# A change to a kernel

A Trainium2 kernel in raw Bass. Each change is traced through the code before it is run; then its result is given, and at the end why.

## The inputs

From the reference program:

~~~python
D_MODEL = 1024
BATCH = 1
SEQ = 256
DEPTH = 1
GRID_W = 64
MEM_LEN = 256
HG_HEADS = 8
HG_DIM = 128
HG_WIDTH = HG_HEADS * HG_DIM
HG_CHUNK = 64
NA_HEADS = 8
NA_DIM = 64
NA_WIDTH = NA_HEADS * NA_DIM
NA_KH = 8
NA_KW = 16
CA_HEADS = 4
CA_DIM = 128
CA_WIDTH = CA_HEADS * CA_DIM
N_BRANCH = 3
D_FF = 2816
CONV_W = 3
EPS = 1e-6
F_FLOOR = 1e-12
MASK_NEG = -1e30
IN_SIZES = (HG_WIDTH,) * 5 + (NA_WIDTH,) * 3 + (CA_WIDTH,) + (D_MODEL,) * N_BRANCH
IN_COLS = sum(IN_SIZES)
DEPTH_2 = 2
N_MIXERS = 2
N_RWKV_LAYERS = (DEPTH_2 + 1) // 2
N_GMLP_LAYERS = DEPTH_2 // 2
N_MEM = 256
RWKV_HEAD = 64
RWKV_HEADS = D_MODEL // RWKV_HEAD
LORA_DECAY = 64
LORA_AAA = 64
LORA_GATE = 160
GN_EPS = 64e-5
GMLP_CHUNK = 128
GMLP_WIDTH = 2 * D_MODEL
GMLP_GROUP_DIM = 128
GMLP_GROUPS = GMLP_WIDTH // GMLP_GROUP_DIM
XATTN_HEADS = 4
XATTN_HEAD_DIM = D_MODEL // XATTN_HEADS
RMS_EPS = 1e-6
_drawn_inputs = setup_inputs
def setup_inputs(seed=0):
    out = dict(first_inputs(seed))
    for name, value in second_inputs(seed + 1).items():
        if name != "x":
            out[name + "_2"] = value
    return out
def setup_inputs(seed=0):
    import zlib
    import numpy as np
    out = dict(_drawn_inputs(seed))
    spreads = {}
    factors = {'norm_mix': 3.487,
     'hg_gnorm': 4.847,
     'na_rpb': 3.557,
     'mem_norm': 8.0,
     'conv_b': 5.129,
     'mem_norm_2': 6.436,
     'xattn_norm_2': 8.0,
     'rwkv_w1_2': 4.467,
     'rwkv_w2_2': 4.595,
     'rwkv_k_k_2': 3.447,
     'rwkv_ln_b_2': 8.0,
     'gmlp_v_norm_2': 6.969,
     'ffn2_norm_2': 3.661,
     'gmlp_b_s_2': 2.883}
    for name, (base, spread) in spreads.items():
        noise = np.random.default_rng([zlib.crc32(name.encode()), seed]).standard_normal(out[name].shape)
        drawn = base * np.exp(spread * noise) if base else spread * noise
        out[name] = __import__('jax').numpy.asarray(drawn.astype(out[name].dtype))
    for name, factor in factors.items():
        out[name] = (out[name] * factor).astype(out[name].dtype)
    return out
~~~

## The kernel

This version passes the check below. Parts that the changes do not touch are left out, as marked.

~~~python
from contextlib import ExitStack
import numpy as np
import concourse.bass as bass
from concourse import mybir
F32 = mybir.dt.float32
F32R = mybir.dt.float32r
I32 = mybir.dt.int32
ALU = mybir.AluOpType
ACT = mybir.ActivationFunctionType
AX = mybir.AxisListType.X
P = 128
D = 1024
KT = D // P
T = 256
# ... lines 15 to 17 left out
FP = KT * T
HG_H, HG_D = 8, 128
NA_H, NA_D, NA_COLS, NA_WIN = 8, 64, 64, 16
CA_H, CA_D = 4, 128
XA_H, XA_D = 4, 256
RW_H, RW_D, CH = 16, 64, 64
NCH = T // CH
GM_W, GM_G = 2048, 16
# ... lines 26 to 36 left out
PARAMS = [
# ... lines 38 to 49 left out
CONSTS = ["ident", "flip", "ones", "head_ones"] + [f"pair{m}" for m in LEVELS] + [f"upper{m}" for m in LEVELS] + [
    "lower1", "strict", "incl", "causal"]
CCOL = {name: 128 * i for i, name in enumerate(CONSTS)}
C_RESET = 128 * len(CONSTS)
C_WINDOW = C_RESET + T
N_CONST = C_WINDOW + NA_COLS
SEGMENTS = [
    ("mem_k", 2, 2), ("mem_v", 2, 2), ("w_in", 40, 40), ("na_o", 4, 2), ("ca_o", 4, 2), ("hg_o", 4, 4),
# ... lines 58 to 62 left out
SEG, BLK = {}, {}
_seg = _blk = 0
for _name, _banks, _blocks in SEGMENTS:
    SEG[_name], BLK[_name] = _seg, _blk
# ... lines 67 to 69 left out
OPERAND = {n: i for i, n in enumerate(
    ["mem", "mix0", "hg", "merged", "ffn0", "ffn1", "rw0", "rw1", "rw2", "rw3", "rw4", "rw5", "lora", "rw_o", "mem2",
     "x0", "ffn2", "ffn3", "mix2", "gm0", "gm1", "x1", "ffn4"])}
RW_ORDER = [0, 1, "b0", "b1", 2, "b2", "b3", 3, "b4", "b5", 4, "b6", "b7", 5, "b8", "b9", "b10", "b11"]
NORM = {n: i for i, n in enumerate(
    ["mem", "mix0", "ffn0", "fin0", "ffn1", "mix1", "mem2", "x0", "ffn2", "ffn3", "mix2", "x1", "ffn4", "fin2"])}
LATE = ("ffn0", "ffn1", "x0", "ffn2", "ffn3", "x1", "ffn4")
PLAIN = {n: i for i, n in enumerate(n for n in NORM if n not in LATE)}
XUP = {n: i for i, n in enumerate(
# ... lines 79 to 85 stand in the diff
merged lora_mid lora_out rw_mix rw_act rw_kk2 rw_kksum rw_kkvar rw_bonus_in rw_bonus_sum rw_cum rw_exp rw_dec
rw_t rw_t_sb rw_m rw_m_sb rw_lm rw_y rw_y_sb rw_z rw_z_sb rw_rhs rw_rhs_sb rw_u rw_u_sb rw_ds rw_s rw_yt
rw_yt_sb rw_mean rw_cent rw_sq rw_var rw_varsb rw_std rw_out gm_vnorm gm_vstd gm_vout gm_mask gm_mix gm_mixed
""".split()
class Bag:
    pass
class Link:
    def __init__(self, eng, sem):
# ... lines 94 to 103 left out
def build(nc, a):
    ctx = ExitStack()
    with ctx:
# ... lines 107 to 109 left out
        def both(name, pages=1):
            at = -(-nc.sbuf_base // 32) * 32
            plain = sb(name, [P, pages * FP])
            split = [nc.alloc_sbuf_tensor_at(f"{name}_r{i}", [P, FP], F32R, offset=at + 4 * FP * i)[:, :]
                     for i in range(pages)]
            return plain, split
        t.x = sb("x", [P, FP])
        t.h, (t.h_r,) = both("h")
        t.sq, (t.sq_r,) = both("sq")
        t.work, (t.work_r,) = both("work")
# ... lines 120 to 122 left out
        t.pages, t.page_r = both("pages", N_PAGES)
        t.page = [t.pages[:, i * FP:(i + 1) * FP] for i in range(N_PAGES)]
        t.const = sb("const", [P, N_CONST])
# ... lines 126 to 157 left out
def load_program(sp, a, t, s):
    def load(n, slot, first=False):
# ... lines 160 to 163 left out
    sp.dma_start(t.const[:], a.consts).then_inc(s["consts_in"], 16)
# ... lines 165 to 167 left out
        load(n, n, first=True)
    sp.dma_start(t.x[:], a.x_t).then_inc(s["x_in"], 16)
    for row in range(T // NA_COLS):
        part = slice(NA_COLS * (1 - row % 2), NA_COLS * (2 - row % 2))
        dst = t.page[14 + row // 2][part, :].rearrange("p (h r c) -> p h r c", h=NA_H, r=4)
        for h in range(NA_H):
            sp.dma_start(dst[:, h], a.bias_window(h, row)).then_inc(s["bias_in"], 16)
# ... lines 175 to 180 left out
def tensor_program(pe, t, s):
# ... lines 182 to 191 left out
    def bank_free(n):
        if not isinstance(n, int) or n >= BANKS:
            pe.wait_ge(s["u_evac"], n - (BANKS - 1))
    def up_block(n, bank, b, act, name=None):
        bank_free(n)
        for hf in range(2):
            w = piece(b, hf)
            for kk in range(4):
                k = 4 * hf + kk
                operand_part(name, k)
                for j in range(2):
                    cols = slice(kk * 256 + j * P, kk * 256 + (j + 1) * P)
                    mm = split_mm(ps[:, bank, j * T:(j + 1) * T], [x[:, cols] for x in w],
# ... lines 205 to 207 left out
    def token_block(n, bank, b, act, name=None):
        bank_free(n)
        for hf in range(2):
            w = piece(b, hf)
            for kk in range(4):
                k = 4 * hf + kk
                operand_part(name, k)
                for tb in range(TB):
                    mm = split_mm(ps[:, bank, tb * 256:(tb + 1) * 256], [x[:, kk * 256:(kk + 1) * 256] for x in w],
# ... lines 217 to 224 stand in the diff
                for k in range(4):
                    mm = split_mm(ps[:, (SEG[seg] + n) % BANKS, j * T:(j + 1) * T],
                                  [x[:, k * 256 + j * P:k * 256 + (j + 1) * P] for x in w],
                                  [x[:, k * T:(k + 1) * T] for x in act], start=j == 0 and k == 0, stop=k == 3)
            mm.then_inc(s["piece_done"], 1)
    def project(seg, act, first=0, n=4, groups=1, token=False, name=None):
        n0, b0 = SEG[seg] + first, BLK[seg] + first
        body = token_block if token else up_block
        if groups > 1:
            with pe.Fori(0, groups) as i:
                for k in range(n):
                    body(i * n + (n0 + k), (n0 + k) % BANKS, At(i * n + (b0 + k), b0 + k), act)
            return
        for k in range(n):
            body(n0 + k, (n0 + k) % BANKS, b0 + k, act, None if k else name)
# ... lines 240 to 244 left out
    def norm_sum(name):
        for hf in range(2):
            pe.wait_ge(s["norm_part"], 2 * NORM[name] + hf + 1)
            mm = pe.matmul(ps[:, 4, 0:T], cst(t, "ones"), t.work[:, hf * T:(hf + 1) * T], start=hf == 0, stop=hf == 1)
        mm.then_inc(s["norm_sum"], 1)
    norm_parts = (t.sq_r, t.h_r)
    def ffn(f, seg, name):
        n, b = SEG[seg], BLK[seg]
# ... lines 253 to 264 left out
        pe.wait_ge(s["norm_var"], NORM[name] + 1)
        if f == 0:
            pe.wait_ge(s["zero_row"], 1)
# ... lines 268 to 280 left out
        for j in range(KT):
# ... lines 282 to 284 left out
            if j % 2:
                mm.then_inc(s["acc_done"], 1)
        pe.wait_ge(s["acc_done"], 4 * (f + 1))
        pe.sem_inc(s["piece_done"], 2)
    def attention(g0, heads, q, k, v, kcs, dcs, dst_rows, bias=None):
        def scores(g):
            h = g - g0
            if g >= 2:
                pe.wait_ge(s["att_exp"], g - 1)
            for qb in range(TB):
                if bias:
                    pe.matmul(ps[:, 4 + g % 2, qb * 256:(qb + 1) * 256], cst(t, "flip"), bias(h, qb),
                              start=True, stop=False, skip_group_check=True)
                for c in range(kcs):
                    mm = pe.matmul(ps[:, 4 + g % 2, qb * 256:(qb + 1) * 256], q(h, c)[:, qb * P:(qb + 1) * P],
                                   k(h, c), start=c == 0 and not bias, stop=c == kcs - 1, skip_group_check=bool(bias))
            mm.then_inc(s["att_scores"], 1)
        def turn(g):
            pe.wait_ge(s["att_prob"], g + 1)
            if g >= 1:
                pe.wait_ge(s["att_turned_sb"], g)
            for qb in range(TB):
                for mb in range(TB):
                    mm = pe.transpose(ps[:, 6, mb * 256 + qb * P:mb * 256 + (qb + 1) * P],
                                      att_buf(t, g)[:, qb * 256 + mb * P:qb * 256 + (mb + 1) * P], cst(t, "ident"))
            mm.then_inc(s["att_turned"], 1)
        def mix(g):
            h = g - g0
            pe.wait_ge(s["att_turned_sb"], g + 1)
            if g >= 1:
                pe.wait_ge(s["att_low"], g)
            for c in range(dcs):
                for mb in range(TB):
                    mm = pe.matmul(ps[dst_rows(h), 7, c * T:(c + 1) * T], v(h, c, mb),
                                   att_turned(t, g)[:, mb * T:(mb + 1) * T], start=mb == 0, stop=mb == TB - 1)
            mm.then_inc(s["att_out"], 1)
        scores(g0)
        for g in range(g0, g0 + heads):
            if g + 1 < g0 + heads:
                scores(g + 1)
            turn(g)
            mix(g)
    pe.wait_ge(s["consts_in"], 32)
    norm_sum("mem")
    mem_parts = (t.page_r[2], t.page_r[1])
    project("mem_k", mem_parts, n=2, name="mem")
    norm_sum("mix0")
    project("mem_v", mem_parts, n=2, token=True)
    project("w_in", norm_parts, name="mix0")
    project("w_in", norm_parts, first=4, token=True)
# ... lines 335 to 341 stand in the diff
    pr = lambda h: slice(NA_D * (h % 2), NA_D * (h % 2 + 1))
    attention(0, NA_H,
              lambda h, c: t.page[5][pr(h), h // 2 * T:(h // 2 + 1) * T],
              lambda h, c: t.page[5][pr(h), half + h // 2 * T:half + (h // 2 + 1) * T],
              lambda h, c, mb: t.page[6][:, mb * 512 + h * NA_D:mb * 512 + (h + 1) * NA_D],
              1, 1, pr, lambda h, qb: t.page[14 + qb][:, h * 256:(h + 1) * 256])
    whole = lambda h: slice(0, P)
    attention(NA_H, CA_H,
              lambda h, c: t.page[6][:, half + h * T:half + (h + 1) * T],
# ... lines 351 to 361 stand in the diff
        if level == "same":
            queries = t.page[0][:, hh * 1024:(hh + 1) * 1024]
        for j in range(8):
            h, b = j // 2, j % 2
            qb = 1 - b if level == 128 else b
            mm = pe.matmul(ps[:, 4 + 2 * (i % 2) + j // 4, (j % 4) * P:(j % 4 + 1) * P],
                           keys[:, h * T + b * P:h * T + (b + 1) * P], queries[:, h * T + qb * P:h * T + (qb + 1) * P],
                           start=True, stop=True)
        mm.then_inc(s["hg_sc"], 1)
    pe.wait_ge(s["hg_kept"], len(HG_STEPS))
    for h in range(HG_H):
# ... lines 373 to 377 left out
        if h % 2:
            mm.then_inc(s["hg_av"], 1)
    for q in range(4):
        pe.wait_ge(s["hg_sq"], q + 1)
        pe.matmul(ps[:, q, :], cst(t, "ones"), t.page[6][:, q * 512:(q + 1) * 512],
                  start=True, stop=True).then_inc(s["hg_var"], 1)
    project("hg_o", (t.page_r[6], t.page_r[5]), name="hg")
    project("w_out", (t.page_r[11], t.page_r[10]), name="merged")
    ffn(0, "ffn0", "ffn0")
    norm_sum("fin0")
    ffn(1, "ffn1", "ffn1")
    norm_sum("mix1")
    for i, seg in enumerate(("rw_r", "rw_k", "rw_v")):
        project(seg, mix_parts(t, i), name=f"rw{i}")
# ... lines 392 to 395 left out
    first = [[x[k // 4][:, (k % 4) * 256:(k % 4) * 256 + 256] for k in range(KT)] for x in (wh, wl)]
# ... lines 397 to 408 left out
    for which in range(3):
# ... lines 410 to 412 left out
        for j in range(KT):
            out = ps[:, 4 + j // 2, (j % 2) * T:(j % 2 + 1) * T]
            cols = slice(j * P, (j + 1) * P)
# ... lines 416 to 422 left out
        if which == 0:
            mm.then_inc(s["lora_mm"], 1)
        else:
            mm.then_inc(s["piece_done"], which)
    for q in range(4):
        pe.wait_ge(s["rw_kk2"], q + 1)
        if q == 0:
            pe.wait_ge(s["u_evac"], SEG["rw_o"])
# ... lines 431 to 465 left out
    def invert_y(c, lv):
        q, buf = inv_at(c, lv), inv_buf(t, c)
# ... lines 468 to 478 left out
    def invert_z(c, lv):
        q, buf, xt = inv_at(c, lv), inv_buf(t, c), inv_xt(t, c)
# ... lines 481 to 500 left out
        page = base[c // 4]
# ... lines 502 to 505 left out
    pe.wait_ge(s["rw_zero"], 1)
    for n_ in range(NCH):
# ... lines 508 to 524 left out
        for c in range(KT):
            for e in range(2):
                cols = slice(c * P + e * RW_D, c * P + (e + 1) * RW_D)
# ... lines 528 to 532 left out
        if n_ < NCH - 1:
            for c in range(KT):
                out = ps[:, c // 4, (c % 4) * P:(c % 4 + 1) * P]
                cols = slice(c * P, (c + 1) * P)
# ... lines 537 to 540 left out
        if n_ % 2:
            for c in range(KT):
                for e in range(2):
                    out = ps[e * RW_D:(e + 1) * RW_D, 4 + c // 2, (c % 2) * T + b * P:(c % 2) * T + (b + 1) * P]
                    cols = slice(c * P + e * RW_D, c * P + (e + 1) * RW_D)
# ... lines 546 to 564 left out
    def memory_attention(i, name):
# ... lines 566 to 568 left out
        pe.wait_ge(s["u_evac"], SEG[f"xq{i}"] + 4)
# ... lines 570 to 574 left out
        for k in range(4):
            n = SEG[f"xo{i}"] + k
            bank_free(n)
            for hf in range(2):
                w = piece(BLK[f"xo{i}"] + k, hf)
                for kk in range(4):
                    c = 4 * hf + kk
                    if k == 0 and c % 2 == 0:
                        pe.wait_ge(s["att_low"], NA_H + CA_H + XA_H * i + c // 2 + 1)
# ... lines 584 to 608 left out
    for q in range(4):
        n, b = SEG["gm_o"] + q, BLK["gm_o"] + 2 * q
        bank_free(n)
        for k4 in range(4):
            w = piece(b + k4 // 2, k4 % 2)
            for j in range(2):
                for kk in range(4):
# ... lines 616 to 618 left out
                    mm = split_mm(ps[:, n % BANKS, j * T:(j + 1) * T],
                                  [x[:, kk * 256 + j * P:kk * 256 + (j + 1) * P] for x in w],
                                  [t.page_r[first + k // KT][:, k % KT * T:(k % KT + 1) * T] for first in (10, 7)],
# ... lines 622 to 625 left out
    norm_sum("fin2")
class At:
    def __init__(self, number, first):
        self.number, self.first = number, first
# ... lines 630 to 633 left out
def block0(b):
    return b if isinstance(b, int) else b.first
def hidden_parts(t, k):
    return t.page_r[2][:, k * 512:(k + 1) * 512], t.work_r[:, k * 512:(k + 1) * 512]
def mix_parts(t, i):
# ... lines 639 to 645 stand in the diff
def att_turned(t, g):
    return t.page[13][:, 1024 + (g % 2) * 512:1024 + (g % 2 + 1) * 512]
def inv_at(c, lv):
    return c // 2 * 2 * (len(LEVELS) - 1) + 2 * lv + c % 2
def inv_buf(t, c):
    buf = t.sq[:, :] if c % 2 == 0 else t.work[:, :]
    parts = Bag()
    parts.lt, parts.lm, parts.x, parts.y = (buf[:, i:i + 512] for i in range(0, 2048, 512))
# ... lines 654 to 666 left out
def norm_table(t, s):
    x, h, seg = t.x[:, :], t.h[:, :], SEG
    up = lambda n, f: (s["x_up"], 4 * f + 2, 2)
# ... lines 670 to 690 left out
def scalar_program(act, a, t, s):
# ... lines 692 to 705 left out
    def highs(seg, first=0, n=4):
        for k in range(n):
            high(BLK[seg] + first + k)
    def operand_high(name, src, dst, ready, width=512):
        for q in range(4):
            c = slice(q * width, (q + 1) * width)
            ready(q)
            f(dst[:, c], src[:, c], ACT.Copy).then_inc(s["op_high"], 1)
    def norm_squares(name, dst):
        i = NORM[name]
        src, (sem, first, step), _, _ = norms[name]
        if i:
            act.wait_ge(s["norm_part"], 2 * i)
        for hf in range(2):
            act.wait_ge(sem, first + step * hf)
            c = slice(hf * 1024, (hf + 1) * 1024)
            f(dst[:, c], src[:, c], ACT.Square).then_inc(s["norm_sq"], 1)
    def norm_root(name):
        act.wait_ge(s["norm_var"], NORM[name] + 1)
        f(t.rstd[:], t.rstd[:], ACT.Sqrt).then_inc(s["norm_std"], 1)
        if name in OPERAND and name not in LATE:
            operand_high(name, norms[name][3], NORM_HIGH(t, name),
                         lambda q: act.wait_ge(s["norm_out"], KT * PLAIN[name] + 2 * (q + 1)))
# ... lines 729 to 731 left out
    def late_norm(name):
        src, (sem, first, step), gain, _ = norms[name]
        for q in range(4):
            act.wait_ge(sem, first + step // 2 * (q - 1))
            for k in (2 * q, 2 * q + 1):
                c = slice(k * T, (k + 1) * T)
                ins = f(t.sq_r[:, c], src[:, c], ACT.Copy, scale=par(t, gain[0], gain[1] + k))
            ins.then_inc(s["op_high"], 1)
        norm_squares(name, t.page[12])
    def take(n, bank, b, dst, func=ACT.Copy):
        act.wait_ge(s["piece_done"], b * 2 + 2)
        src = ps[:, bank, :]
        if len(dst.shape) == 3:
            src = src.rearrange("p (b c) -> p b c", b=dst.shape[1])
        f(dst, src, func).then_inc(s["u_evac"], 1)
    def take_run(seg, page, first=0, n=4, func=ACT.Copy):
        for k in range(n):
            high(BLK[seg] + first + k)
            take(SEG[seg] + first + k, (SEG[seg] + first + k) % BANKS, BLK[seg] + first + k,
                 page[:, k * 512:(k + 1) * 512], func)
    def take_groups(seg, page0, first, groups, func=ACT.Copy):
        n0, b0 = SEG[seg] + first, BLK[seg] + first
        with act.Fori(0, groups) as i:
            for k in range(4):
                b = At(i * 4 + (b0 + k), b0 + k)
                high(b)
                take(None, (n0 + k) % BANKS, b,
                     t.pages[:, bass.ds(i * FP + (page0 * FP + k * 512), 512)], func)
    def take_tokens(seg, region, width, first=0, n=4, func=ACT.Copy):
        for k in range(n):
# ... lines 762 to 768 stand in the diff
            if g >= 2:
                act.wait_ge(s["att_turned"], g - 1)
            for qb in range(TB):
                src = ps[:, 4 + g % 2, qb * 256:(qb + 1) * 256]
                ins = f(buf[:, qb * 256:(qb + 1) * 256], src, ACT.Exp, bias=t.stat[:, st + 2 + qb:st + 3 + qb],
                        scale=scale, accum_out=t.stat[:, st + 4 + qb:st + 5 + qb])
            ins.then_inc(s["att_exp"], 1)
        exp(g0)
        for g in range(g0, g0 + heads):
            if g + 1 < g0 + heads:
                exp(g + 1)
            act.wait_ge(s["att_turned"], g + 1)
            if g >= 2:
                act.wait_ge(s["att_out"], g - 1)
            f(att_turned(t, g), ps[:, 6, :], ACT.Copy).then_inc(s["att_turned_sb"], 1)
            act.wait_ge(s["att_out"], g + 1)
# ... lines 785 to 790 stand in the diff
    norm("mem")
    norm_squares("mix0", t.sq)
    act.wait_ge(s["lb_zero"], 1)
    f(t.lb[:, 16:32], t.lb[:, 0:16], ACT.Exp).then_inc(s["lb_exp"], 1)
    take_run("mem_k", t.page[10], n=2)
    norm_root("mix0")
    take_tokens("mem_v", t.page[10][:, 1024:2048], 512, n=2)
    take_run("w_in", t.page[0])
    take_tokens("w_in", t.page[1], D, first=4)
    take_groups("w_in", 2, 8, 4)
    take_tokens("w_in", t.page[6][:, 0:1024], 512, first=24, n=2)
    take_run("w_in", t.page[6][:, 1024:2048], first=26, n=2)
    act.wait_ge(s["u_evac"], SEG["w_in"] + 20)
# ... lines 804 to 828 stand in the diff
        f(t.page[5][:, c], ps[:, 4 + q, :], ACT.Copy, scale=HG_D ** -0.5).then_inc(s["hg_o"], 1)
        act.wait_ge(s["hg_o"], q + 1)
        f(t.page[6][:, c], t.page[5][:, c], ACT.Square).then_inc(s["hg_sq"], 1)
    for q in range(4):
        act.wait_ge(s["hg_varsb"], q + 1)
        f(t.page[2][:, q * 512:(q + 1) * 512], t.page[2][:, q * 512:(q + 1) * 512], ACT.Sqrt).then_inc(s["hg_std"], 1)
    operand_high("hg", t.page[5], t.page_r[6], lambda q: act.wait_ge(s["hg_out"], q + 1))
    highs("hg_o")
    operand_high("merged", t.page[10], t.page_r[11], lambda q: act.wait_ge(s["merged"], q + 1))
    highs("w_out")
    def hidden_high(fi, st, k):
        act.wait_ge(s["hidden_made"], st + (fi * FIT + 1))
        f(hidden_parts(t, k)[0], t.work[:, k * 512:(k + 1) * 512], ACT.Copy).then_inc(s["hidden_high"], 1)
# ... lines 842 to 849 left out
        def two_steps(i, first=False):
# ... lines 851 to 869 left out
    def conv_middle(st, tile, k, half):
        act.wait_ge(s["u_evac"], st * 2 + (SEG["ffn0"] + half + 1))
# ... lines 872 to 880 left out
    def conv_gate(st, tile, k, first):
        if not first:
            act.wait_ge(s["hidden_made"], st - 1)
# ... lines 884 to 892 left out
    def swiglu(fi, seg):
        def gate(st, tile, k, first):
# ... lines 895 to 911 left out
    act.wait_ge(s["inner_zero"], 1)
# ... lines 913 to 919 left out
    for which, name in ((0, "rwkv_w0_2"), (1, "rwkv_a0_2")):
        if which:
            act.wait_ge(s["piece_done"], 2 * BLK["lora"] + 4)
        else:
            act.wait_ge(s["lora_mm"], 1)
# ... lines 925 to 932 left out
    for q in range(4):
        c = slice(q * 512, (q + 1) * 512)
        act.wait_ge(s["rw_kk"], q + 1)
        f(t.sq[:, c], t.page[1][:, c], ACT.Square).then_inc(s["rw_kk2"], 1)
# ... lines 937 to 942 left out
    f(t.page[3], t.page[3], ACT.Exp, scale=-RATE).then_inc(s["rw_exp"], 1)
    f(t.page[4], t.page[2], ACT.Exp, scale=RATE).then_inc(s["rw_exp"], 1)
    f(t.page[10], t.page[2], ACT.Exp, scale=-RATE).then_inc(s["rw_exp"], 1)
    for q in range(12):
        dst = (t.page[1], t.page[2], t.page[4])[q // 4]
        b, half = q % 4 // 2, q % 2
        act.wait_ge(s["rw_t"], q + 1)
        f(dst[:, b * D + half * 512:b * D + (half + 1) * 512], ps[:, 4 + q % 4, :], ACT.Copy).then_inc(s["rw_t_sb"], 1)
# ... lines 951 to 955 left out
    for n_ in range(NCH):
        po = slice(CH * (n_ % 2), CH * (n_ % 2 + 1))
        act.wait_ge(s["rw_rhs"], n_ + 1)
        f(t.page[5][po, 512:1024], ps[po, 1, :], ACT.Copy, scale=-1.0).then_inc(s["rw_rhs_sb"], 1)
# ... lines 960 to 968 left out
    for q in range(4):
        c = slice(q * 512, (q + 1) * 512)
        act.wait_ge(s["rw_cent"], q + 1)
        f(t.sq[:, c], t.page[8][:, c], ACT.Square).then_inc(s["rw_sq"], 1)
# ... lines 973 to 976 left out
    operand_high("rw_o", t.page[7], t.page_r[10], lambda q: act.wait_ge(s["rw_out"], q + 1))
# ... lines 978 to 1002 left out
    act.wait_ge(s["u_evac"], SEG["gm_v"] + 8)
# ... lines 1004 to 1006 left out
    act.wait_ge(s["gm_vvar"], 1)
    f(t.stat[:, 18:20], t.stat[:, 18:20], ACT.Sqrt).then_inc(s["gm_vstd"], 1)
    for page in range(2):
# ... lines 1010 to 1015 left out
    act.wait_ge(s["norm_out"], KT * len(PLAIN))
    act.dma_start(a.out, t.h[:, :]).then_inc(s["out_done"], 16)
    act.wait_ge(s["out_done"], 16)
def vector_program(dve, t, s):
# ... lines 1020 to 1022 left out
    ts, tt, stt = dve.tensor_scalar, dve.tensor_tensor, dve.scalar_tensor_tensor
    def low(b):
        b0 = block0(b) + AHEAD
        if isinstance(b, int) and b0 >= N_BLK:
            return
        b = b + AHEAD
        for hf in range(2):
            i = (2 * b0 + hf) % PIECE_SLOTS
            dve.wait_ge(s["high_done"], b * 2 + (hf + 1))
            tt(t.wl[i][:], t.raw[b0 % 2][:, hf * 1024:(hf + 1) * 1024], t.wh[i][:].bitcast(F32),
               ALU.subtract).then_inc(s["low_done"], 1)
    def lows(seg, first=0, n=4):
        for k in range(n):
            low(BLK[seg] + first + k)
    def low_groups(seg, first, groups):
        with dve.Fori(0, groups) as i:
            for k in range(4):
                low(At(i * 4 + (BLK[seg] + first + k), BLK[seg] + first + k))
    def operand_low(name, src, high, dst, width=512):
        for q in range(4):
            c = slice(q * width, (q + 1) * width)
            dve.wait_ge(s["op_high"], 4 * OPERAND[name] + q + 1)
            tt(dst[:, c], src[:, c], high[:, c].bitcast(F32), ALU.subtract).then_inc(s["op_low"], 1)
    def norm_parts(name, squares):
        for hf in range(2):
            dve.wait_ge(s["norm_sq"], 2 * NORM[name] + hf + 1)
            dve.tensor_reduce(t.work[:, hf * T:(hf + 1) * T],
                              squares[:, hf * 1024:(hf + 1) * 1024].rearrange("p (k t) -> p t k", k=4), AX,
                              ALU.add).then_inc(s["norm_part"], 1)
    def norm_variance(name):
        dve.wait_ge(s["norm_sum"], NORM[name] + 1)
        link(ts(t.rstd[:], ps[:, 4, 0:T], 1.0 / D, EPS, ALU.mult, ALU.add))
        dve.reciprocal(t.rstd[:], t.rstd[:]).then_inc(s["norm_var"], 1)
    def norm_scale(name):
        norm_variance(name)
        src, _, gain, dst = norms[name]
        dve.wait_ge(s["norm_std"], NORM[name] + 1)
        for k in range(KT):
            c = slice(k * T, (k + 1) * T)
            stt(dst[:, c], src[:, c], par(t, gain[0], gain[1] + k), t.rstd[:],
                ALU.mult, ALU.mult).then_inc(s["norm_out"], 1)
        if name in OPERAND:
            operand_low(name, dst, NORM_HIGH(t, name), NORM_LOW(t, name))
    def norm(name):
        norm_parts(name, t.sq)
        norm_scale(name)
    def late_norm(name):
        src, _, gain, _ = norms[name]
        for q in range(4):
            dve.wait_ge(s["op_high"], 4 * OPERAND[name] + q + 1)
            for k in (2 * q, 2 * q + 1):
                c = slice(k * T, (k + 1) * T)
                ins = stt(t.h_r[:, c], src[:, c], par(t, gain[0], gain[1] + k), t.sq_r[:, c].bitcast(F32),
                          ALU.mult, ALU.subtract)
            ins.then_inc(s["op_low"], 1)
        norm_parts(name, t.page[12])
# ... lines 1079 to 1081 left out
    def residual(seg, first=0, n=4):
        for k in range(first, first + n):
            n_ = SEG[seg] + k
            low(BLK[seg] + k)
            dve.wait_ge(s["piece_done"], 2 * (BLK[seg] + k) + 2)
            c = slice(k * 512, (k + 1) * 512)
            tt(t.x[:, c], ps[:, n_ % BANKS, :], t.x[:, c], ALU.add).then_inc(s["u_evac"], 1)
    def ffn_residual(f_, scale):
        for q in range(4):
# ... lines 1091 to 1097 stand in the diff
            dve.wait_ge(s["att_scores"], g + 1)
            link(dve.tensor_reduce(t.stat[:, st:st + 2], src, AX, ALU.max))
            ts(t.stat[:, st + 2:st + 4], t.stat[:, st:st + 2], -scale, None,
               ALU.mult).then_inc(s["att_max"], 1)
        def low_out(g):
            lo, hi, high_, low_ = dst(g - g0)
            dve.wait_ge(s["att_high"], g + 1)
            tt(low_, ps[lo:hi, 7, 0:cols], high_.bitcast(F32), ALU.subtract).then_inc(s["att_low"], 1)
        pre(g0)
        for g in range(g0, g0 + heads):
            if g + 1 < g0 + heads:
                pre(g + 1)
            st, buf = (g % 2) * 8, att_buf(t, g)
            dve.wait_ge(s["att_exp"], g + 1)
            link(dve.reciprocal(t.stat[:, st + 6:st + 8], t.stat[:, st + 4:st + 6]))
            for qb in range(TB):
                c = slice(qb * 256, (qb + 1) * 256)
                ins = ts(buf[:, c], buf[:, c], t.stat[:, st + 6 + qb:st + 7 + qb], None, ALU.mult)
# ... lines 1116 to 1121 stand in the diff
    dve.wait_ge(s["consts_in"], 32)
    logits = par(t, "hg_lb_logits", 0, 16)
    tt(t.lb[:, 0:16], logits, logits, ALU.subtract).then_inc(s["lb_zero"], 1)
    norm("mem")
    dve.wait_ge(s["lb_exp"], 1)
# ... lines 1127 to 1130 left out
    link(ts(t.lb[:, 16:32], t.lb[:, 0:16], -1.0, 1.0, ALU.mult, ALU.add))
    norm_parts("mix0", t.sq)
    lows("mem_k", n=2)
    norm_scale("mix0")
    lows("mem_k", 2, 2)
# ... lines 1136 to 1142 stand in the diff
            c = slice(h * T, (h + 1) * T)
            ins = ts(fp[:, c], fp[:, c], t.lb[:, 16 + 8 * d + h:17 + 8 * d + h], t.lb[:, 8 * d + h:8 * d + h + 1],
# ... lines 1145 to 1180 stand in the diff
            dve.wait_ge(s["u_evac"], n + 1)
            if seg == "ca_o":
                link(tt(t.page[10][:, c], t.page[10][:, c], t.work[:, c], ALU.add))
    def expo(i):
        level, hh = HG_STEPS[i]
        if level == "same":
            return
        half = slice(hh * 1024, (hh + 1) * 1024)
        eg, eh = hg_buf(t, i)
        cf, cb = t.page[11][:, half], t.page[12][:, half]
        if i >= 2:
            dve.wait_ge(s["hg_sc"], i - 1)
        if level == 128:
            v = lambda ap: ap.rearrange("p (h c m) -> p h c m", h=4, c=NCH)
            cf, cb, eg, eh = v(cf), v(cb), v(eg), v(eh)
            tf = lambda c: cf[:, :, c, CH - 1:CH].broadcast_to([P, 4, CH])
            tb = lambda c: cb[:, :, c, 0:1].broadcast_to([P, 4, CH])
            tt(eg[:, :, 0], tf(0), cf[:, :, 0], ALU.subtract)
            tt(eg[:, :, 1], tf(1), cf[:, :, 1], ALU.subtract)
            tt(eg[:, :, 2], tb(2), cb[:, :, 2], ALU.subtract)
            link(tt(eg[:, :, 3], tb(3), cb[:, :, 3], ALU.subtract))
            tt(eg[:, :, 0], eg[:, :, 0], tf(1), ALU.add)
            tt(eg[:, :, 3], eg[:, :, 3], tb(2), ALU.add)
            tt(eh[:, :, 0], cb[:, :, 0], tb(1), ALU.add)
            dve.tensor_copy(eh[:, :, 1], cb[:, :, 1])
            dve.tensor_copy(eh[:, :, 2], cf[:, :, 2])
            tt(eh[:, :, 3], cf[:, :, 3], tf(2), ALU.add).then_inc(s["hg_expo"], 1)
            return
        v = lambda ap: ap.rearrange("p (g two m) -> p g two m", two=2, m=level)
        n = 1024 // (2 * level)
        cf, cb, eg, eh = v(cf), v(cb), v(eg), v(eh)
        lastf = cf[:, :, 0, level - 1:level].broadcast_to([P, n, level])
        firstb = cb[:, :, 1, 0:1].broadcast_to([P, n, level])
        tt(eg[:, :, 0], lastf, cf[:, :, 0], ALU.subtract)
        tt(eg[:, :, 1], firstb, cb[:, :, 1], ALU.subtract)
        if level == CH:
            dve.tensor_copy(eh[:, :, 0], cb[:, :, 0])
            dve.tensor_copy(eh[:, :, 1], cf[:, :, 1]).then_inc(s["hg_expo"], 1)
        else:
            tt(eh[:, :, 0], cb[:, :, 0], firstb, ALU.subtract)
            tt(eh[:, :, 1], cf[:, :, 1], lastf, ALU.subtract).then_inc(s["hg_expo"], 1)
    def decayed(i):
        level, hh = HG_STEPS[i]
        half = slice(hh * 1024, (hh + 1) * 1024)
# ... lines 1225 to 1238 stand in the diff
        bank = 4 + 2 * (i % 2)
        dve.wait_ge(s["hg_sc"], i + 1)
        if level in (64, 128):
            dst = t.page[14 if level == 64 else 15][:, half]
            dve.tensor_copy(dst.rearrange("p (a c) -> p a c", a=2), ps[:, bank:bank + 2, :]).then_inc(s["hg_kept"], 1)
        else:
            mask = cst(t, "ident" if level == "same" else f"pair{level}").bitcast(I32)
            dve.copy_predicated(t.page[14][:, half].rearrange("p (n c) -> p n c", n=8),
                                mask.unsqueeze(1).broadcast_to([P, 8, P]),
                                ps[:, bank:bank + 2, :].rearrange("p a (n c) -> p (a n) c", c=P)).then_inc(s["hg_kept"], 1)
    dve.wait_ge(s["hg_silu"], 2)
    expo(0)
    for i in range(len(HG_STEPS)):
        if i + 1 < len(HG_STEPS):
            expo(i + 1)
        decayed(i)
# ... lines 1255 to 1260 stand in the diff
        dve.wait_ge(s["hg_var"], q + 1)
        link(ts(t.page[2][:, c], ps[:, q, :], 1.0 / HG_D, EPS, ALU.mult, ALU.add))
        dve.reciprocal(t.page[2][:, c], t.page[2][:, c]).then_inc(s["hg_varsb"], 1)
    for q in range(4):
        c = slice(q * 512, (q + 1) * 512)
        dve.wait_ge(s["hg_std"], q + 1)
        link(tt(t.page[5][:, c], t.page[5][:, c], t.page[2][:, c], ALU.mult))
        stt(t.page[5][:, c], t.page[5][:, c], par(t, "hg_gnorm"), t.page[4][:, c],
            ALU.mult, ALU.mult).then_inc(s["hg_out"], 1)
    operand_low("hg", t.page[5], t.page_r[6], t.page_r[5])
    for k in range(4):
        n = SEG["hg_o"] + k
        c = slice(k * 512, (k + 1) * 512)
        low(BLK["hg_o"] + k)
        dve.wait_ge(s["piece_done"], 2 * (BLK["hg_o"] + k) + 2)
        tt(t.work[:, c], ps[:, n % BANKS, :], t.page[7][:, c], ALU.mult).then_inc(s["u_evac"], 1)
        dve.wait_ge(s["u_evac"], n + 1)
        tt(t.page[10][:, c], t.page[10][:, c], t.work[:, c], ALU.add).then_inc(s["merged"], 1)
    operand_low("merged", t.page[10], t.page_r[11], t.page_r[10])
    residual("w_out")
    def hidden(fi, st, k, make):
# ... lines 1282 to 1284 left out
        dve.wait_ge(s["hidden_high"], st + (fi * FIT + 1))
        high_, low_ = hidden_parts(t, k)
        tt(low_, t.work[:, k * 512:(k + 1) * 512], high_.bitcast(F32), ALU.subtract).then_inc(s["hidden_ready"], 1)
    def ffn(fi, seg, early, step, links):
# ... lines 1289 to 1292 left out
        dve.wait_ge(s["norm_std"], NORM[seg] + 1)
# ... lines 1294 to 1317 left out
    def conv_scale(st, k, half):
        dve.wait_ge(s["piece_done"], 2 * BLK["ffn0"] + 2 + 2 * half if isinstance(st, int) and st == 0
                    else st * 6 + (2 * BLK["ffn0"] + 2 * half))
        scaled(t.page[13][:, k * 1024 + half * 512:k * 1024 + (half + 1) * 512],
               ps[:, (SEG["ffn0"] + 2 * k + half) % BANKS, :].rearrange("p (n t) -> p n t", n=2),
               2).then_inc(s["u_evac"], 1)
    def conv_taps(st, tile, k, half):
        dve.wait_ge(s["conv_mid"], st * 2 + (half + 1))
# ... lines 1326 to 1334 left out
    def conv_step(st, tile, k):
# ... lines 1336 to 1340 left out
        hidden(0, st, k, lambda out: tt(out, t.page[k][:, 0:512], t.page[k][:, 512:1024],
                                        ALU.mult).then_inc(s["hidden_made"], 1))
# ... lines 1343 to 1345 left out
    def swiglu(fi, seg):
# ... lines 1347 to 1352 left out
        def step(st, tile, k):
            gate = t.work[:, 1024 + k * 512:1536 + k * 512]
            dve.wait_ge(s["gate_ready"], st + ((fi - 1) * FIT + 1))
            link(scaled(gate, gate.rearrange("p (n t) -> p n t", n=2), 2))
            def make(out):
                dve.wait_ge(s["piece_done"], 2 * b + 4 if isinstance(st, int) and st == 0 else st * 6 + (2 * b + 2))
                tt(out, ps[:, (n0 + 2 * k + 1) % BANKS, :], gate, ALU.mult).then_inc(s["hidden_made"], 1)
                dve.wait_ge(s["hidden_made"], st + (fi * FIT + 1))
                dve.sem_inc(s["u_evac"], 2)
# ... lines 1362 to 1366 left out
    dve.wait_ge(s["norm_out"], KT * (PLAIN["mix1"] + 1))
# ... lines 1368 to 1371 left out
    dve.memset(t.work[0:64, T:2 * T], 0.0).then_inc(s["inner_zero"], 1)
# ... lines 1373 to 1388 left out
    dve.wait_ge(s["u_evac"], SEG["rw_o"])
# ... lines 1390 to 1437 left out
    def chunk_matrices(c):
        buf, xt = inv_buf(t, c), inv_xt(t, c)
# ... lines 1440 to 1452 left out
    for c0 in range(0, KT, 2):
        chunk_matrices(c0)
        chunk_matrices(c0 + 1)
        for lv in range(len(LEVELS) - 1):
            for c in (c0, c0 + 1):
                buf, xt = inv_buf(t, c), inv_xt(t, c)
# ... lines 1459 to 1463 left out
    dve.memset(t.page[6][:, 0:1024], 0.0).then_inc(s["rw_zero"], 1)
# ... lines 1465 to 1480 left out
    for q in range(4):
        c = slice(q * 512, (q + 1) * 512)
        dve.wait_ge(s["rw_mean"], q + 1)
        stt(t.page[8][:, c], ps[:, q, :], -1.0 / RW_D, t.page[8][:, c], ALU.mult, ALU.add).then_inc(s["rw_cent"], 1)
# ... lines 1485 to 1507 left out
    def memory_attention(i):
# ... lines 1509 to 1511 left out
        dve.wait_ge(s["norm_std"], NORM[f"x{i}"] + 1)
        for k in range(4):
# ... lines 1514 to 1516 left out
            scaled(t.page[0][:, k * 512:(k + 1) * 512],
                   ps[:, (SEG[f"xq{i}"] + k) % BANKS, :].rearrange("p (n t) -> p n t", n=2),
                   2).then_inc(s["u_evac"], 1)
# ... lines 1520 to 1527 left out
    cols = lambda ap: ap.rearrange("p (g c) -> p g c", g=GM_G)
# ... lines 1529 to 1534 left out
    dve.reciprocal(t.stat[:, 18:20], t.stat[:, 18:20]).then_inc(s["gm_vvar"], 1)
# ... lines 1536 to 1539 left out
    for q in range(8):
# ... lines 1541 to 1543 left out
        ins = tt(tmp.rearrange("p (g b c) -> p g b c", g=2, b=2),
                 ps[:, 4 + q % 2, :].rearrange("p (g b c) -> p g b c", g=2, b=2),
                 bias.unsqueeze(2).broadcast_to([P, 2, 2, P]), ALU.add)
        link(ins)
        tt(t.pages[:, 7 * FP + q * 512:7 * FP + (q + 1) * 512], tmp, t.pages[:, q * 512:(q + 1) * 512],
           ALU.mult).then_inc(s["gm_mixed"], 1)
    for page in range(2):
        operand_low(f"gm{page}", t.page[7 + page], t.page_r[10 + page], t.page_r[7 + page])
    for q in range(4):
        c = slice(q * 512, (q + 1) * 512)
        lows("gm_o", 2 * q, 2)
        dve.wait_ge(s["piece_done"], 2 * (BLK["gm_o"] + 2 * q) + 4)
        tt(t.x[:, c], ps[:, (SEG["gm_o"] + q) % BANKS, :], t.x[:, c], ALU.add).then_inc(s["u_evac"], 1)
# ... lines 1557 to 1559 left out
def pool_program(pool, t, s):
    pool.memset(t.zrow[:], 0.0).then_inc(s["zero_row"], 1)
    pool.wait_ge(s["consts_in"], 32)
    pool.wait_ge(s["bias_in"], 16 * 4 * NA_H)
    for page in (14, 15):
        table = t.page[page].rearrange("p (n c) -> p n c", c=NA_COLS)
        window = t.const[:, C_WINDOW:C_WINDOW + NA_COLS].unsqueeze(1).broadcast_to([P, 32, NA_COLS])
# ... lines 1567 to 1572 stand in the diff
                q, buf = inv_at(c, lv), inv_buf(t, c)
                if lv == 0:
                    pool.wait_ge(s["rw_m_sb"], 3 * c + 1)
                else:
                    pool.wait_ge(s["rw_y"], q - 1)
                m = LEVELS[len(LEVELS) - 2 - lv]
                v = lambda ap: ap.rearrange("p (n c) -> p n c", c=P)
                pool.tensor_tensor(v(buf.lm), v(buf.lt), cst(t, f"upper{m}").unsqueeze(1).broadcast_to([P, 4, P]),
# ... lines 1581 to 1607 left out
def k_blocks(w, cols=256):
# ... lines 1609 to 1652 left out
def param_table(i):
    cols = [i[name].reshape(-1, P).T for name, _ in PARAMS]
# ... lines 1655 to 1684 left out
~~~

## The check

Each version is built for the chip and then run in the instruction-level simulator with its race detector on. The run must end, and the outputs must be finite and agree with the reference within bounds. A version can fail by a data race, a semaphore race, a deadlock, NaN or inf, wrong values, a read of memory that it has not written, or a refusal by the build. The simulator fills memory that was never written with NaN and refuses most reads of bytes that still belong to an earlier tile.

## Change 1, to the kernel above

~~~diff
--- before.py
+++ after.py
@@ -79,7 +79,7 @@
     ["w_out", "ffn0", "ffn1", "rw_o", "xo0", "ffn2", "ffn3", "gm_o", "xo1", "ffn4"])}
 SEM_NAMES = """
 consts_in x_in mem_in mem2_in bias_in rows_in out_done piece_done high_done low_done op_high op_low u_evac
-att_low zero_row inner_zero hidden_made hidden_high att_high norm_sq norm_part acc_done norm_sum norm_var norm_std norm_out x_up
+att_low zero_row inner_zero hidden_made hidden_high att_high att_gates norm_sq norm_part acc_done norm_sum norm_var norm_std norm_out x_up
 gate_ready gate_scaled hidden_ready conv_mid gelu_ready dve_chain pool_chain att_scores att_max att_exp att_prob
 att_turned att_turned_sb att_out lb_zero lb_exp bias_ready conv_done hg_sig hg_silu hg_floor hg_log rw_kk
 rw_zero lora_mm gm_vvar hg_expo hg_exp hg_gh hg_sc hg_kept hg_av hg_o hg_sq hg_var hg_varsb hg_std hg_out
@@ -217,8 +217,8 @@
                                   [x[:, k * T + tb * P:k * T + (tb + 1) * P] for x in act],
                                   start=hf == 0 and tb == 0 and kk == 0, stop=k == KT - 1, weights_move=True)
             mm.then_inc(s["piece_done"], 1)
-    def half_project(seg, act):
-        for n in range(4):
+    def half_project(seg, act, first):
+        for n in range(first, first + 2):
             bank_free(SEG[seg] + n)
             w = piece(BLK[seg] + n // 2, n % 2)
             for j in range(2):
@@ -335,7 +335,7 @@
     project("w_in", norm_parts, first=8, groups=4)
     project("w_in", norm_parts, first=24, n=2, token=True)
     project("w_in", norm_parts, first=26, n=2)
-    project("w_in", norm_parts, first=28, groups=3)
+    project("w_in", norm_parts, first=28)
     half = FP // 2
     pe.wait_ge(s["u_evac"], SEG["w_in"] + 28)
     pe.wait_ge(s["bias_ready"], 2)
@@ -351,11 +351,15 @@
               lambda h, c: t.page[10][:, h * T:(h + 1) * T],
               lambda h, c, mb: t.page[10][:, half + mb * 512 + h * CA_D:half + mb * 512 + (h + 1) * CA_D],
               1, 1, whole)
-    pe.wait_ge(s["att_low"], NA_H + CA_H)
-    half_project("na_o", (t.sq_r[:, 0:half], t.h_r[:, 0:half]))
-    half_project("ca_o", (t.sq_r[:, half:FP], t.h_r[:, half:FP]))
     for i, (level, hh) in enumerate(HG_STEPS):
-        pe.wait_ge(s["hg_gh"], i + 1)
+        if i < 8:
+            project("w_in", norm_parts, first=32 + i, n=1)
+        elif i < 12:
+            if i == 8:
+                pe.wait_ge(s["att_low"], NA_H + CA_H)
+            out = (t.work_r if i < 10 else t.page_r[5])
+            half_project("na_o" if i < 10 else "ca_o", (out[:, 0:half], out[:, half:FP]), i % 2 * 2)
+        pe.wait_ge(s["hg_gh"], 2 * (i + 1))
         if i >= 2:
             pe.wait_ge(s["hg_kept"], i - 1)
         keys, queries = hg_buf(t, i)
@@ -639,7 +643,7 @@
     return t.page_r[10 + i], t.page_r[1 + i]
 HG_STEPS = [(level, hh) for level in (64, *LEVELS, 128, "same") for hh in range(2)]
 def hg_buf(t, i):
-    buf = t.page[13] if i % 2 == 0 else t.sq[:, :]
+    buf = t.page[13] if i % 2 == 0 else t.page[6]
     return buf[:, 1024:2048], buf[:, 0:1024]
 def att_buf(t, g):
     return t.page[13][:, (g % 2) * 512:(g % 2 + 1) * 512]
@@ -762,7 +766,7 @@
             high(BLK[seg] + first + k)
             dst = region.rearrange("p (b c) -> p b c", b=TB)[:, :, k * 256:(k + 1) * 256]
             take(SEG[seg] + first + k, (SEG[seg] + first + k) % BANKS, BLK[seg] + first + k, dst, func)
-    def attention(g0, heads, scale, cols, dst):
+    def attention(g0, heads, scale, cols, dst, chores=()):
         def exp(g):
             buf, st = att_buf(t, g), (g % 2) * 8
             act.wait_ge(s["att_max"], g + 1)
@@ -785,6 +789,8 @@
             out = dst(g - g0)
             rows = slice(out[0], out[1])
             f(out[2], ps[rows, 7, 0:cols], ACT.Copy).then_inc(s["att_high"], 1)
+            if g - g0 < len(chores):
+                chores[g - g0]()
     act.wait_ge(s["consts_in"], 32)
     for b in range(-AHEAD, 0):
         high(b)
@@ -804,25 +810,32 @@
     for src, dst in ((2, 11), (3, 12)):
         f(t.page[dst], t.page[src], ACT.Sigmoid).then_inc(s["hg_sig"], 1)
         f(t.page[src], t.page[src], ACT.Sigmoid, scale=-1.0).then_inc(s["hg_sig"], 1)
-    take_groups("w_in", 7, 28, 3, ACT.Sigmoid)
+    take_run("w_in", t.page[7], first=28, func=ACT.Sigmoid)
     f(t.page[0], t.page[0], ACT.Silu).then_inc(s["hg_silu"], 1)
     f(t.page[4], t.page[4], ACT.Silu).then_inc(s["hg_silu"], 1)
-    for i in range(2):
+    def forget_log(i):
         act.wait_ge(s["hg_floor"], i + 1)
         f(t.page[11 + i], t.page[11 + i], ACT.Ln).then_inc(s["hg_log"], 1)
     def na_dst(h):
         lo = NA_D * (h % 2)
-        return lo, lo + NA_D, t.sq_r[lo:lo + NA_D, h // 2 * T:(h // 2 + 1) * T]
-    attention(0, NA_H, NA_D ** -0.5, T, na_dst)
-    attention(NA_H, CA_H, CA_D ** -0.5, T, lambda h: (0, P, t.sq_r[:, 1024 + h * T:1024 + (h + 1) * T]))
-    highs("na_o", n=2)
-    highs("ca_o", n=2)
+        return lo, lo + NA_D, t.work_r[lo:lo + NA_D, h // 2 * T:(h // 2 + 1) * T]
+    wait_a_head = lambda: None
+    attention(0, NA_H, NA_D ** -0.5, T, na_dst,
+              (wait_a_head, lambda: forget_log(0), wait_a_head, lambda: forget_log(1)))
+    attention(NA_H, CA_H, CA_D ** -0.5, T, lambda h: (0, P, t.page_r[5][:, h * T:(h + 1) * T]))
     for i, (level, hh) in enumerate(HG_STEPS):
-        if level == "same":
-            continue
-        act.wait_ge(s["hg_expo"], i + 1)
-        buf = t.page[13] if i % 2 == 0 else t.sq[:, :]
-        f(buf, buf, ACT.Exp).then_inc(s["hg_exp"], 1)
+        if level != "same":
+            act.wait_ge(s["hg_expo"], i + 1)
+            buf = t.page[13] if i % 2 == 0 else t.page[6]
+            f(buf, buf, ACT.Exp).then_inc(s["hg_exp"], 1)
+        if i < 8:
+            take_run("w_in", t.page[8 + i // 4][:, i % 4 * 512:], first=32 + i, n=1)
+        elif i < 12:
+            highs("na_o" if i < 10 else "ca_o", i % 2, 1)
+        if i == 7:
+            act.wait_ge(s["u_evac"], SEG["w_in"] + 40)
+            for page in (8, 9):
+                f(t.page[page], t.page[page], ACT.Sigmoid).then_inc(s["att_gates"], 1)
     for q in range(4):
         c = slice(q * 512, (q + 1) * 512)
         act.wait_ge(s["hg_av"], q + 1)
@@ -1091,7 +1104,7 @@
             c = slice(q * 512, (q + 1) * 512)
             dve.wait_ge(s["acc_done"], 4 * f_ + q + 1)
             stt(t.x[:, c], ps[:, 4 + q, :], scale, t.x[:, c], ALU.mult, ALU.add).then_inc(s["x_up"], 1)
-    def attention(g0, heads, scale, cols, dst):
+    def attention(g0, heads, scale, cols, dst, chores=()):
         def pre(g):
             st = (g % 2) * 8
             src = ps[:, 4 + g % 2, :].rearrange("p (b m) -> p b m", b=TB)
@@ -1116,6 +1129,8 @@
             ins.then_inc(s["att_prob"], 1)
             if g > g0:
                 low_out(g - 1)
+            if g - g0 < len(chores):
+                chores[g - g0]()
         low_out(g0 + heads - 1)
     for b in range(-AHEAD, 0):
         low(b)
@@ -1136,7 +1151,8 @@
     lows("w_in", n=8)
     low_groups("w_in", 8, 4)
     lows("w_in", 24, 4)
-    for d in range(2):
+    reset = t.const[:, C_RESET:C_RESET + T]
+    def forget(d):
         dve.wait_ge(s["hg_sig"], 2 * d + 1)
         fp = t.page[11 + d]
         for h in range(HG_H):
@@ -1145,36 +1161,37 @@
                      ALU.mult, ALU.add)
         link(ins)
         ts(fp, fp, F_FLOOR, None, ALU.max).then_inc(s["hg_floor"], 1)
+    def keys(d):
         dve.wait_ge(s["hg_sig"], 2 * d + 2)
         kp = t.page[2 + d]
         for h in range(HG_H):
             c = slice(h * T, (h + 1) * T)
             ins = ts(kp[:, c], kp[:, c], t.lb[:, 16 + 8 * d + h:17 + 8 * d + h], None, ALU.mult)
         link(ins)
-    low_groups("w_in", 28, 3)
-    reset = t.const[:, C_RESET:C_RESET + T]
-    for d in range(2):
+    def running(d, half):
         dve.wait_ge(s["hg_log"], d + 1)
-        for h in range(HG_H):
+        for h in range(4 * half, 4 * half + 4):
             c = t.page[11 + d][:, h * T:(h + 1) * T]
             if d:
                 c = c[:, ::-1]
             ins = dve.tensor_tensor_scan(c, reset, c, 0.0, ALU.mult, ALU.add)
         link(ins)
+    lows("w_in", 28, 4)
     def na_dst(h):
-        lo, c = NA_D * (h % 2), slice(h // 2 * T, (h // 2 + 1) * T)
-        return lo, lo + NA_D, t.sq_r[lo:lo + NA_D, c], t.h_r[lo:lo + NA_D, c]
+        lo, c = NA_D * (h % 2), h // 2 * T
+        return (lo, lo + NA_D, t.work_r[lo:lo + NA_D, c:c + T], t.work_r[lo:lo + NA_D, 1024 + c:1024 + c + T])
     def ca_dst(h):
-        c = slice(1024 + h * T, 1024 + (h + 1) * T)
-        return 0, P, t.sq_r[:, c], t.h_r[:, c]
-    attention(0, NA_H, NA_D ** -0.5, T, na_dst)
+        return 0, P, t.page_r[5][:, h * T:(h + 1) * T], t.page_r[5][:, 1024 + h * T:1024 + (h + 1) * T]
+    attention(0, NA_H, NA_D ** -0.5, T, na_dst,
+              (lambda: forget(0), lambda: keys(0), lambda: forget(1), lambda: keys(1),
+               lambda: running(0, 0), lambda: running(0, 1), lambda: running(1, 0), lambda: running(1, 1)))
     attention(NA_H, CA_H, CA_D ** -0.5, T, ca_dst)
-    for seg, gate in (("na_o", 8), ("ca_o", 9)):
-        for k in range(4):
+    def gated(m):
+        seg, gate = (("na_o", 8), ("ca_o", 9))[m // 2]
+        dve.wait_ge(s["att_gates"], m // 2 + 1)
+        for k in (m % 2 * 2, m % 2 * 2 + 1):
             n = SEG[seg] + k
             c = slice(k * 512, (k + 1) * 512)
-            if k % 2 == 0:
-                low(BLK[seg] + k // 2)
             dve.wait_ge(s["piece_done"], 2 * BLK[seg] + k + 1)
             dst = t.page[10] if seg == "na_o" else t.work
             tt(dst[:, c], ps[:, n % BANKS, :], t.page[gate][:, c], ALU.mult).then_inc(s["u_evac"], 1)
@@ -1225,14 +1242,10 @@
         eg, eh = hg_buf(t, i)
         if level == "same":
             dve.wait_ge(s["hg_sc"], i - 1)
-            tt(eg, t.page[2][:, half], t.page[3][:, half], ALU.add).then_inc(s["hg_gh"], 1)
+            tt(eg, t.page[2][:, half], t.page[3][:, half], ALU.add).then_inc(s["hg_gh"], 2)
             return
         dve.wait_ge(s["hg_exp"], i + 1)
-        v = lambda ap: ap.rearrange("p (g two m) -> p g two m", two=2, m=level)
-        tt(eh, eh, t.page[0][:, half], ALU.mult)
-        eg = v(eg)
-        tt(eg[:, :, 0], eg[:, :, 0], v(t.page[2][:, half])[:, :, 0], ALU.mult)
-        tt(eg[:, :, 1], eg[:, :, 1], v(t.page[3][:, half])[:, :, 1], ALU.mult).then_inc(s["hg_gh"], 1)
+        tt(eh, eh, t.page[0][:, half], ALU.mult).then_inc(s["hg_gh"], 1)
     def keep(i):
         level, hh = HG_STEPS[i]
         half = slice(hh * 1024, (hh + 1) * 1024)
@@ -1255,6 +1268,12 @@
         if i:
             keep(i - 1)
             dve.wait_ge(s["hg_kept"], i)
+        if i < 8:
+            lows("w_in", 32 + i, 1)
+        elif i < 12:
+            lows("na_o" if i < 10 else "ca_o", i % 2, 1)
+        if 9 <= i < 13:
+            gated(i - 9)
     keep(len(HG_STEPS) - 1)
     for q in range(4):
         c = slice(q * 512, (q + 1) * 512)
@@ -1567,6 +1586,15 @@
         pool.tensor_tensor(table, table, window, ALU.add).then_inc(s["pool_chain"], 1)
         pool.wait_ge(s["pool_chain"], page - 13)
         pool.tensor_scalar(t.page[page], t.page[page], NA_D ** 0.5, None, ALU.mult).then_inc(s["bias_ready"], 1)
+    for i, (level, hh) in enumerate(HG_STEPS):
+        if level == "same":
+            continue
+        half = slice(hh * 1024, (hh + 1) * 1024)
+        v = lambda ap: ap.rearrange("p (g two m) -> p g two m", two=2, m=level)
+        eg = v(hg_buf(t, i)[0])
+        pool.wait_ge(s["hg_exp"], i + 1)
+        pool.tensor_tensor(eg[:, :, 0], eg[:, :, 0], v(t.page[2][:, half])[:, :, 0], ALU.mult)
+        pool.tensor_tensor(eg[:, :, 1], eg[:, :, 1], v(t.page[3][:, half])[:, :, 1], ALU.mult).then_inc(s["hg_gh"], 1)
     for c0 in range(0, KT, 2):
         for lv in range(len(LEVELS) - 1):
             for c in (c0, c0 + 1):
~~~

### Trace

1. Hunks in order.
- `SEM_NAMES` gains `att_gates`.
- `half_project(seg, act, first)` now does two half blocks per call.
- PE: `project("w_in", ..., first=28)` does 4 blocks instead of 12. Blocks 32 to 39 move into the `HG_STEPS` loop at `i < 8`; na_o and ca_o follow at `i` = 8 to 11. The score wait becomes `hg_gh >= 2 * (i + 1)`.
- `hg_buf` for odd `i` moves from `t.sq` to `t.page[6]`.
- ACT: attention gets `chores`, `forget_log` among them. Outputs go to `work_r` and `page_r[5]`. Exps interleave with `take_run`, and `att_gates` is incremented twice.
- DVE: `forget`, `keys` and `running` become chores. Low parts go to the upper halves of `work_r` and `page_r[5]`. `gated(m)` runs at `i` = 9 to 12. `decayed` keeps only the `eh` product and increments `hg_gh` by 1, or by 2 for "same".
- Pool: a new loop does the two `eg` products and increments `hg_gh` by 1.

2. Do the new attention outputs overwrite live data? NA reads q and k from `page[5]`. CA writes `page_r[5]` from g = 8, on ACT after `act.wait_ge(s["att_out"], g + 1)`, so PE has completed matmul 8, issued after every NA score. Since MATMULs complete in program order, as the Trainium skill's TensorE page says, the NA readers are finished. NA's high parts take columns 0 to 1023 of `work` and the low parts 1024 to 2047, so the two are disjoint. Then `half_project` slices `0:half` and `half:FP`, which match.

3. Does odd `hg_buf` in `page[6]` collide with NA v or CA q? DVE writes it first in `expo(1)`, after `low_out` of the last head, which waits `att_high` 12. ACT raises that after `att_out` 12, so PE is done with `page[6]`. The move also frees `sq` and `h` for the projections of blocks 32 to 39, whose `norm_parts` must stay whole; with hg_buf and the attention outputs moved, no printed writer of this phase touches them before `i = 8`.

4. Can the chores deadlock? ACT calls `forget_log(0)` after head 1 and waits `hg_floor` 1; DVE runs `forget(0)` after `att_prob` of head 0. ACT's `forget_log(1)` follows head 3, and DVE's `forget(1)` sits at head 2. DVE's `running(0, 0)` at head 4 waits `hg_log` 1, which ACT gives at head 1. Each wait looks backward, so none closes a cycle.

5. Do the banks and `u_evac` counts hold? na_o half 0 is PE step 8. ca_o half 0 at step 10 needs `bank_free`, i.e. na_o evacuation 1; `gated(0)` at DVE `i = 9` gives two. ca_o half 2 at step 11 needs three, and `gated(1)` at `i = 10` supplies them. `gated` waits `att_gates`, raised after ACT waits `u_evac` for w_in 40, so ACT and DVE increments of `u_evac` stay in sequence. `gated(2)` writes `work` only after a ca_o `piece_done`, hence after PE read na_o's operand there. The scores use banks 4 to 7, and these projections use banks modulo `BANKS`; the definition of `BANKS` is left out, though the norm and attention code treats bank 4 upward as separate.

6. Are Pool's operands legal and written? `eg`, `page[2]` and `page[3]` are SBUF, so the ban on PSUM for GpSimd is respected. ACT's Exp over the whole buffer ends before `hg_exp` i + 1, and `keys(0)`, `keys(1)` precede `expo(0)` on DVE. The two Pool products touch disjoint halves of each pair, so neither reads what the other wrote.

7. `hg_gh` now has two incrementing engines. PE waits `2 * (i + 1)` and means "DVE's step i and Pool's step i". Can 2 be reached otherwise for `i = 0`? DVE issues `expo(0)`, `expo(1)`, then `decayed(0)`. Thus `hg_expo` reaches 2 without `decayed(0)`, since for `i = 1` the `if i >= 2` wait is skipped. ACT does exp 0, then `take_run` of block 32, then waits `hg_expo` 2 and does exp 1, giving `hg_exp` 2. Pool step 0 waits `hg_exp` 1 and step 1 waits `hg_exp` 2. Neither waits on DVE's product.

8. Could the interposed `take_run` supply the missing order? It waits `piece_done` for block 32. PE runs that projection before its own `hg_gh` wait for step 0. The low part for block 32 belongs to an earlier `low` call, because `low(b)` produces `b + AHEAD` and an unpreceded first block must come from before. The body of `high` is left out; on the printed lines the raw buffer alternates over two slots, and its earlier occupant's low part belongs to blocks 28 to 31 or earlier for the usual prefetch distance. No printed wait leads back to `decayed(0)`.

9. So Pool 0 plus Pool 1 can make `hg_gh` equal 2 while DVE's `eh` product of step 0 is pending. PE would then read `queries` as raw exponentials without the factor `page[0]`. Normal timing hides it: DVE's one product takes about as long as Pool's slower two, and exp 1 must also finish first. Yet that is speed, not order; the skill's overview says engines run in parallel and synchronise only through semaphores.

10. Is it confined to the first trip? Middle trip, `i = 5`: DVE's `expo(6)` precedes `decayed(5)`, so ACT can finish exp 6 and Pool can do step 6 before DVE's step 5. The total before is 10; Pool 5 and Pool 6 make 12, exactly PE's threshold. In the other direction, `expo(i + 2)` waits `hg_sc` i + 1 before `decayed(i + 1)`, which does hold DVE behind PE's step i. At the tail that guard vanishes, since `expo` returns at once for "same": DVE's increment of 128's second half, or the `then_inc(s["hg_gh"], 2)` of "same", can stand in for a lagging Pool step. The wait there on `hg_sc >= i - 1` covers only step i - 2.

11. Weighing. Steps 2 to 6 show no certain failure, deadlock or illegal operand. The fault is the shared `hg_gh`: PE's first wait for 2 can be met by Pool's increments for steps 0 and 1 instead of one from each engine, and nothing printed orders the second Pool increment after DVE's first. A detector that follows ordering should report that at the first score step; a data race on `hg_buf` is the consequence of the same flaw and ranks behind it. Finite and correct numbers are likely on the nominal schedule, so the forecast is a semaphore race.

Verdict before the run: it fails with a semaphore race (chance of passing: 10 in 100).

### Result

The version failed with a semaphore race.

~~~text
SemaphoreRace: Pool (I-16208) increments semaphore 156:hg_gh from 3 to 4 and is not ordered after PE (I-1648)'s wait for it >= 2, which can be met by DVE (I-13207) (incremented it to 1) and also by this update: on hardware the wait may pass after either.
~~~

## Trying a fix

Steps 9 and 11 found it: Pool's increment of `hg_gh` from 3 to 4 is its step 1, unordered after PE's first wait for 2, which counted DVE's increment to 1. The repair needs one count per producing engine; step 10's later steps share the slip and the cure.

~~~diff
--- before.py
+++ after.py
@@ -83,5 +83,5 @@
 gate_ready gate_scaled hidden_ready conv_mid gelu_ready dve_chain pool_chain att_scores att_max att_exp att_prob
 att_turned att_turned_sb att_out lb_zero lb_exp bias_ready conv_done hg_sig hg_silu hg_floor hg_log rw_kk
-rw_zero lora_mm gm_vvar hg_expo hg_exp hg_gh hg_sc hg_kept hg_av hg_o hg_sq hg_var hg_varsb hg_std hg_out
+rw_zero lora_mm gm_vvar hg_expo hg_exp hg_gh hg_eg hg_sc hg_kept hg_av hg_o hg_sq hg_var hg_varsb hg_std hg_out
 merged lora_mid lora_out rw_mix rw_act rw_kk2 rw_kksum rw_kkvar rw_bonus_in rw_bonus_sum rw_cum rw_exp rw_dec
 rw_t rw_t_sb rw_m rw_m_sb rw_lm rw_y rw_y_sb rw_z rw_z_sb rw_rhs rw_rhs_sb rw_u rw_u_sb rw_ds rw_s rw_yt
@@ -360,5 +360,7 @@
             out = (t.work_r if i < 10 else t.page_r[5])
             half_project("na_o" if i < 10 else "ca_o", (out[:, 0:half], out[:, half:FP]), i % 2 * 2)
-        pe.wait_ge(s["hg_gh"], 2 * (i + 1))
+        pe.wait_ge(s["hg_gh"], i + 1)
+        if level != "same":
+            pe.wait_ge(s["hg_eg"], i + 1)
         if i >= 2:
             pe.wait_ge(s["hg_kept"], i - 1)
@@ -1243,5 +1245,5 @@
         if level == "same":
             dve.wait_ge(s["hg_sc"], i - 1)
-            tt(eg, t.page[2][:, half], t.page[3][:, half], ALU.add).then_inc(s["hg_gh"], 2)
+            tt(eg, t.page[2][:, half], t.page[3][:, half], ALU.add).then_inc(s["hg_gh"], 1)
             return
         dve.wait_ge(s["hg_exp"], i + 1)
@@ -1595,5 +1597,5 @@
         pool.wait_ge(s["hg_exp"], i + 1)
         pool.tensor_tensor(eg[:, :, 0], eg[:, :, 0], v(t.page[2][:, half])[:, :, 0], ALU.mult)
-        pool.tensor_tensor(eg[:, :, 1], eg[:, :, 1], v(t.page[3][:, half])[:, :, 1], ALU.mult).then_inc(s["hg_gh"], 1)
+        pool.tensor_tensor(eg[:, :, 1], eg[:, :, 1], v(t.page[3][:, half])[:, :, 1], ALU.mult).then_inc(s["hg_eg"], 1)
     for c0 in range(0, KT, 2):
         for lv in range(len(LEVELS) - 1):
~~~

Each semaphore now has one incrementing engine, so PE's wait for `i + 1` on both can only mean DVE's and Pool's own step `i`. The "same" steps have no Pool product and wait for DVE alone, at one increment per step. One more semaphore should fit, since `hg_gh` is number 156 and the names after it are few against 256. The main risk is a second fault hidden in the moved projections, in `u_evac` or in the left-out `high` and `load` lines. Chance of passing: 77 in 100.

The patched version passed the check.

The pass confirms that one count per engine cures the fault: PE's waits for `i + 1` on `hg_gh` and `hg_eg` take DVE's and Pool's increments separately. It also bears out the moved projections and the `u_evac` counts that the forecast held open, in the simulator, as the patched version was not run on a chip. The four hunks were not tested singly. The patch costs one semaphore and leaves the split of the work between DVE and Pool as the change made it.

## Why change 1 failed

The rule comes from the message: an increment beyond those that a wait counts on, if it could also meet that wait, must be ordered after the wait or after the increments that the wait counted. Pool's step 1 is ordered after neither PE's wait nor DVE's increment for step 0. In the kernel before the change, DVE alone raised `hg_gh`. A chip could be harmed, since the overview skill page has engines synchronise only through semaphores; PE could read unmultiplied queries (not run).

The trace in hindsight. The forecast before the change was run was right. Step 7 decided it by asking "Can 2 be reached otherwise", and step 9 named Pool steps 0 and 1; both hold. Step 9's aside on timing was loose: DVE's one product covers 1024 columns and Pool's two together cover as many, so on the slower engine the pair takes longer, not about as long.

Step 8 rested on the left-out body of `high` and "the usual prefetch distance", and step 5 assumed a value for `BANKS`; the message settles the first, since a Pool update ordered after `decayed(0)` would follow the increments that the wait counted and would be safe, and the pass bears out the bank counts. Step 10's tail case, where DVE's later increments stand in for a lagging Pool step, was a further form of the fault (not run); the patched version lacks it, because `hg_eg` is raised by Pool alone.

To carry over. When two engines raise the same semaphore, as after a change that splits one engine's work between them, check whether a later increment of one engine can meet the summed threshold before the other's current one. If so, the sum does not show that both engines have done the step that the wait is for.
